# A change to a kernel

A Trainium2 kernel in raw Bass for eight cores. Each change is traced through the code before it is run; then its result is given, and at the end why.

## The inputs

From the reference program:

~~~python
D_MODEL = 1024
BATCH = 1
SEQ = 1024
DEPTH = 2
CHUNK = 64
HEAD_DIM = 64
A_HEADS = 8
A_LEFT_CHUNKS = 8
A_MAX_REL = 256
B_Q_HEADS = 8
B_KV_HEADS = 2
B_GROUP = B_Q_HEADS // B_KV_HEADS
B_WINDOW = 128
B_LEFT_CHUNKS = B_WINDOW // CHUNK - 1
ROPE_THETA = 10000.0
RMS_EPS = 1e-6
WIDTH_A = A_HEADS * HEAD_DIM
WIDTH_B = B_Q_HEADS * HEAD_DIM
KV_WIDTH_B = B_KV_HEADS * HEAD_DIM
SPLITS = (WIDTH_A, WIDTH_A, WIDTH_A, WIDTH_A, WIDTH_B, KV_WIDTH_B, KV_WIDTH_B, WIDTH_B, D_MODEL, D_MODEL)
D_IN = sum(SPLITS)
kernel_name = "hybrid_chunked_relbias_swa_sink_gated_merge"
_drawn_inputs = setup_inputs
def setup_inputs(seed: int = 0) -> dict:
    key = jax.random.key(seed)
    ks = jax.random.split(key, 10)
    x = jax.random.normal(ks[0], (BATCH, SEQ, D_MODEL), jnp.float32)
    offsets = jax.random.randint(ks[1], (BATCH,), 0, 100000, dtype=jnp.int32)
    positions = offsets[:, None] + jnp.arange(SEQ, dtype=jnp.int32)[None, :]
    norm_g = 1.0 + 0.05 * jax.random.normal(ks[2], (DEPTH, D_MODEL), jnp.float32)
    w_in = jax.random.normal(ks[3], (DEPTH, D_MODEL, D_IN), jnp.float32) * D_MODEL ** -0.5
    rel_bias = 0.5 * jax.random.normal(ks[4], (DEPTH, A_HEADS, 2 * A_MAX_REL + 1), jnp.float32)
    sinks = 0.5 * jax.random.normal(ks[5], (DEPTH, B_Q_HEADS), jnp.float32)
    w_a_out = jax.random.normal(ks[6], (DEPTH, WIDTH_A, D_MODEL), jnp.float32) * WIDTH_A ** -0.5
    w_b_out = jax.random.normal(ks[7], (DEPTH, WIDTH_B, D_MODEL), jnp.float32) * WIDTH_B ** -0.5
    w_out = jax.random.normal(ks[8], (DEPTH, D_MODEL, D_MODEL), jnp.float32) * D_MODEL ** -0.5
    final_g = 1.0 + 0.05 * jax.random.normal(ks[9], (D_MODEL,), jnp.float32)
    return {"x": x, "positions": positions, "norm_g": norm_g, "w_in": w_in,
            "rel_bias": rel_bias, "sinks": sinks, "w_a_out": w_a_out,
            "w_b_out": w_b_out, "w_out": w_out, "final_g": final_g}
def setup_inputs(seed=0):
    import zlib
    import numpy as np
    out = dict(_drawn_inputs(seed))
    spreads = {}
    factors = {'norm_g': 6.359, 'sinks': 8.0}
    for name, (base, spread) in spreads.items():
        noise = np.random.default_rng([zlib.crc32(name.encode()), seed]).standard_normal(out[name].shape)
        drawn = base * np.exp(spread * noise) if base else spread * noise
        out[name] = __import__('jax').numpy.asarray(drawn.astype(out[name].dtype))
    for name, factor in factors.items():
        out[name] = (out[name] * factor).astype(out[name].dtype)
    return out
~~~

## The kernel

This version passes the check below. Parts that the changes do not touch are left out, as marked.

~~~python
from collections import namedtuple
from contextlib import ExitStack
import concourse.bass as bass
import numpy as np
from concourse import mybir
F32 = mybir.dt.float32
F32R = mybir.dt.float32r
I32 = mybir.dt.int32
ACT = mybir.ActivationFunctionType
ALU = mybir.AluOpType
CORES = 8
P = 128
DEPTH = 2
SEQ = 1024
D = 1024
CHUNK = 64
HD = 64
HEADS = 8
LEFT = {"A": 4, "B": 1}
A_MAX_REL = 256
WIDTH = HEADS * HD
# ... lines 22 to 29 left out
KC = D // P
ST = SEQ // P
HP = HEADS // 2
COL = dict(zip(("qA", "kA", "vA", "zA", "qB", "kB", "vB", "zB", "gA", "gB"),
               np.cumsum([0, WIDTH, WIDTH, WIDTH, WIDTH, WIDTH, KVW, KVW, WIDTH, D]).tolist()))
QT = ([3, 4, 5, 6, 7], [7])
KT = ([0, 1, 2, 3, 4, 5, 6, 7], [3, 4, 5, 6, 7])
KBT = ([2, 3, 4, 5, 6, 7], [6, 7])
NQ = [len(q) * P for q in QT]
NA = 3
# ... lines 40 to 47 stand in the diff
TAB_STEPS = 17
MASK_STEPS = 13
PI2 = (6.25, 135 / 2 ** 12, 237 / 2 ** 20)
PI2 += (2 * np.pi - sum(PI2),)
Unit = namedtuple("Unit", "g i l which p u m keys")
def plan_units():
    units = []
    for l in range(DEPTH):
        i = 0
        for which in "AB":
            for p in range(HP):
                for u in (range(2) if which == "A" else [None]):
                    for m in QT[l]:
                        keys = list(range(max(0, m - LEFT[which]), m + 1))
                        units.append(Unit(len(units), i, l, which, p, u, m, keys))
# ... lines 63 to 65 left out
OF_LAYER = [[t for t in UNITS if t.l == l] for l in range(DEPTH)]
END = [OF_LAYER[l][-1].g + 1 for l in range(DEPTH)]
FIRST_B = [[t for t in OF_LAYER[l] if t.which == "B"][0].i for l in range(DEPTH)]
# ... lines 69 to 82 left out
W = {(l, *b): l * NW + i for l in range(DEPTH) for i, b in enumerate(BLOCKS[l])}
# ... lines 84 to 97 left out
for n in range(2 * NW):
    FORMER[n] = held.get(slot(n))
# ... lines 100 to 102 left out
def add_piece(l, kind, a, b, blocks, tiles):
    PN[l, kind, a, b] = len(PIECES)
    PIECES.append(Piece(len(PIECES), l, kind, a, b, [W[(l, *x)] for x in blocks], tiles))
# ... lines 106 to 123 left out
def spread(l, pieces, first, last):
    chunks = [(n, c) for n in pieces for c in range(KC * len(PIECES[n].tiles))]
    steps = last - first + 1
    for s in range(steps):
        some = chunks[len(chunks) * s // steps:len(chunks) * (s + 1) // steps]
        for n in sorted({n for n, _ in some}):
            of = [c for m, c in some if m == n]
            FILL[l].setdefault(first + s, []).append((n, of[0], of[-1] + 1))
V_FIRST = [v_pieces(0, 0, HT[0]), None]
# ... lines 133 to 142 left out
V_FIRST[1] = [n for t in HT[1] for half in range(2) for n in v_pieces(1, half, [t])]
# ... lines 144 to 162 left out
for l in range(DEPTH):
# ... lines 164 to 181 left out
def staged_at(l, s):
    return [x.n for x in PIECES if x.l == l and x.kind in STAGED and ENDS.get(x.n) == s]
def out_at(l, s):
    return [x.n for x in PIECES if x.l == l and OUT_AT.get(x.n) == s]
FIRST_USE, LAST_PIECE = {}, {}
# ... lines 187 to 189 left out
for l in range(DEPTH):
    for s in sorted(FILL[l], reverse=True):
        for n, c, _ in FILL[l][s]:
            if c == 0:
                for w in PIECES[n].blocks:
                    FIRST_USE[w] = s
SPLIT_AT = [{}, {}]
for n, s in ((6, 2), (7, 4), (8, 8), (9, 12), (10, 19), (11, 24), (12, 26), (13, 27), (14, 30), (15, 32), (16, 37), (17, 38),
             (18, 41), (19, 42), (20, 46), (21, 47), (22, 49), (23, 50), (24, 52), (25, 53), (26, 56), (27, 58), (28, 60)):
    SPLIT_AT[0].setdefault(s, []).append(n)
LATE0 = 29
# ... lines 201 to 207 stand in the diff
EARLY = 6
def release_step(n):
    return ENDS.get(LAST_PIECE.get(FORMER[n]), -9)
LOAD_AT = [{}, {}]
for n in range(EARLY, LATE0):
    s = max(release_step(n), 42 if n in (20, 21) else -9)
    LOAD_AT[0].setdefault(max(s, -1), []).append(n)
LOADS1 = W[1, "qA", 2]
for n in range(LOADS1, OUT1):
    LOAD_AT[1].setdefault(max(release_step(n), -1), []).append(n)
LOAD_AT[1][12] += range(OUT1, OUT1 + 4)
BIAS_BUFS = 3
# ... lines 220 to 225 left out
for l in range(DEPTH):
    for b in range(2 * HP):
        z = OUT_AT[PN[0, "Z", b, 1]] if l == 0 else OUT_AT[PN[1, "Z2", b // 2, 0]]
        GATE_AT[l].setdefault(max(z + 1, last_unit(l, b) + LAG_Y), []).append(b)
def build(nc, x, positions, norm_g, weights, rel_bias, sinks, final_g, rope_freq, pad, out):
    ctx = ExitStack()
    with ctx:
# ... lines 233 to 253 left out
        table = at("table", [DEPTH * HEADS, TW], F32, 136)
        ext = at("ext", [DEPTH * HEADS, EXT], F32, 141)
# ... lines 256 to 259 left out
        q1_st = at("q1_st", [P, HEADS, 2, P], F32R, 144)
# ... lines 261 to 270 left out
        bias = [at(f"bias{i}", [P, SW], F32, 188 + 2.5 * i) for i in range(BIAS_BUFS)]
# ... lines 272 to 286 left out
        corner = at("corner", [P, 2, CHUNK], F32, 195.5)
        pad_bc = at("pad_bc", [P, SEQ], F32R, 196)
        pad_f = at("pad_f", [P, SEQ], F32, 196)
        mask_b = at("mask_b", [P, 6, P], F32, 200)
# ... lines 291 to 309 left out
        ext_dram = nc.dram_tensor("ext_dram", [DEPTH * HEADS, EXT + 1], F32, kind="Internal").ap()
        bias_dram = nc.dram_tensor("bias_dram", [DEPTH * HEADS, P, SW], F32, kind="Internal").ap()
# ... lines 312 to 316 left out
        bias_in = [sem(f"bias_in{i}") for i in range(BIAS_BUFS)]
        bias_out = [sem(f"bias_out{i}") for i in range(3)]
        (table_in, rope_in, sinks_in, norm_in, pad_in, gain_in, out_s, ext_ready, ext_out, ident_s, tab, tab_act, no_sq,
         masks_set, bias_set, hi_act, hi_pool, lo_pool, lo_dve, sq_done, ms_in, ms_done, rt_done, rs_done,
         xs_done, ht_ps, ht_hi, ht_lo, pj_done, pj_hi, pj_out, rope_m, rope_o, rt_ps, vb_hi, z2_tanh, z2_out, g2_out,
         qk_done, sk_done, mx_done, ex_done, ri_done, pr_done, tr_done, ph_done, pl_done, av_done, y_half, y_mid, y_done,
         zy_done, yg_h, yg_l, g_done, sig_done, yo_done, mm_done, mt_ps, mg_h, mg_l, o_done, x_new, fin_y) = [
             sem(n) for n in (
                 "table_in rope_in sinks_in norm_in pad_in gain_in out_s ext_ready ext_out ident_s tab tab_act no_sq "
                 "masks_set bias_set hi_act hi_pool lo_pool lo_dve sq_done ms_in ms_done rt_done rs_done "
                 "xs_done ht_ps ht_hi ht_lo pj_done pj_hi pj_out rope_m rope_o rt_ps vb_hi z2_tanh z2_out g2_out "
# ... lines 328 to 334 stand in the diff
        SPLIT_ORDER += [n for n in list(range(LATE1, OUT1)) + list(range(OUT1 + 4, 2 * NW)) if n not in SPLIT_ORDER]
        NTH = {n: i for i, n in enumerate(SPLIT_ORDER)}
        def so_far(engine, n):
            return sum(engine(a) == engine(n) for a in SPLIT_ORDER[:NTH[n] + 1])
        def hi_done(n):
            return {"act": hi_act, "pool": hi_pool}[hi_engine(n)], so_far(hi_engine, n)
# ... lines 341 to 389 left out
        def head(t):
            return t.l * HEADS + 2 * t.p + t.u
# ... lines 392 to 423 left out
        BIAS_HEADS = DEPTH * HEADS
# ... lines 425 to 433 left out
        def _(sp):
            x_v = x.rearrange("(m p) c -> p m c", p=P)
            def load(n):
                if FORMER[n] is not None:
                    sp.wait_ge(*used(FORMER[n]))
                elif n >= OUT1:
                    sp.wait_ge(av_done, OF_LAYER[1][FIRST_B[1]].g)
                elif n >= NW:
                    sp.wait_ge(o_done, len(O_UNITS[0]))
                    sp.wait_ge(ht_ps, HT0[1] + 2)
                elif n >= 18:
                    sp.wait_ge(av_done, OF_LAYER[0][FIRST_B[0]].g)
                raw, _, _ = w_parts(n)
                sp.dma_start(raw, weights[n // NW, block_id(n)]).then_inc(w_in[slot(n)], 16)
            def load_x(l, t):
                sp.dma_start(x_tile(l, t), x_v[:, t, :]).then_inc((x_in, x_res)[l][t], 16)
            def load_bias(h):
                sp.wait_ge(bias_out[0 if h < BIAS_BUFS else 1 if h < HEADS else 2], 16)
                sp.dma_start(bias[h % BIAS_BUFS][:, :], bias_dram[h]).then_inc(bias_in[h % BIAS_BUFS], 16)
            def bias_rows(i, first, end):
                src = bass.AP(ext_dram.tensor, first * (EXT + 1) + P - 1, [[EXT + 1, end - first], [-1, P], [1, SW]])
                sp.dma_start(bias_dram[first:end], src).then_inc(bias_out[i], 16)
# ... lines 456 to 474 stand in the diff
            sp.wait_ge(ext_out, 16)
            bias_rows(0, 0, BIAS_BUFS)
            for n in range(4, EARLY):
# ... lines 478 to 489 stand in the diff
                            sp.wait_ge(mx_done, former.g + 1)
                            load_bias(h)
            steps(0)
            for n in range(LATE0, NW - 2):
                load(n)
                if n == LATE0 + 8:
                    sp.wait_ge(yg_l, 2 * HP)
                    sp.dma_start(norm_row[1][:, :], norm_g[1:2].to_broadcast([P, D])).then_inc(norm_in, 16)
            sp.wait_ge(yo_done, 2 * KC)
            for t in QT[0]:
                load_x(1, t)
            sp.wait_ge(mg_l, KC)
            for h in range(HEADS, HEADS + BIAS_BUFS):
                load_bias(h)
            for n in range(NW - 2, LOADS1):
                load(n)
            steps(1)
            sp.wait_ge(qk_done, END[1])
            sp.dma_start(g_row[:, :], final_g.to_broadcast([P, D])).then_inc(gain_in, 16)
            for n in range(OUT1 + 4, 2 * NW):
                load(n)
            for half in range(2):
                sp.wait_ge(fin_y, half + 1)
                cols = slice(half * D // 2, (half + 1) * D // 2)
                sp.dma_start(out[:, cols], y_fin[:, cols]).then_inc(out_s, 16)
            sp.wait_ge(out_s, 32)
        @block.gpsimd
        def _(pool):
# ... lines 518 to 523 left out
            def split_hi(n):
                if hi_engine(n) == "pool":
                    raw, hi, _ = w_parts(n)
                    pool.wait_ge(*landed(n))
                    pool.tensor_scalar(hi, raw, 1.0, 1.0, ALU.mult, ALU.mult).then_inc(hi_pool, 1)
            def split_lo(n):
                if lo_engine(n) == "pool":
                    raw, hi, lo = w_parts(n)
                    pool.wait_ge(*hi_done(n))
                    pool.tensor_tensor(lo, raw, hi.bitcast(F32), ALU.subtract).then_inc(lo_pool, 1)
            def split(n):
                split_hi(n)
                split_lo(n)
            n_masks = [0]
            def step(ins):
                n_masks[0] += 1
                ins.then_inc(masks_set, 1)
                pool.wait_ge(masks_set, n_masks[0])
            def masks():
                early = slice(0, CHUNK)
                step(pool.memset(ones[:, :].bitcast(F32), 1.0))
                step(pool.memset(corner[:, :, :], 0.0))
                step(pool.memset(corner[CHUNK:P, 0, :], -BIG))
                step(pool.memset(corner[early, 1, :], -BIG))
# ... lines 548 to 557 stand in the diff
                b = bias[h % BIAS_BUFS][:, :]
                pool.wait_ge(bias_in[h % BIAS_BUFS], 16 * (h // BIAS_BUFS + 1))
                ends = b.rearrange("p (n c) -> p n c", c=CHUNK)[:, 0:SW // CHUNK:SW // CHUNK - 1, :]
                pool.tensor_tensor(ends, ends, corner[:, :, :], ALU.add).then_inc(bias_set, 1)
            def sinks_of(t):
                former = t.g - len(s_buf[t.l])
                if t.i >= len(s_buf[t.l]):
                    pool.wait_ge(tr_done, GROUP0[former + 1])
                h = t.l * HEADS + 2 * t.p
                pool.tensor_copy(s_pair(t)[:, :, 2 * P:2 * P + 1], nsink[:, h:h + 2].unsqueeze(2)).then_inc(sk_done, 1)
            def probs(t):
                i = t.g % 8
                pool.wait_ge(ri_done, t.g + 1)
                if t.which == "A":
                    s = s_of(t)[:, 0:len(t.keys) * P]
                    pool.tensor_scalar(s, s, rinv[:, i, 0:1], 1.0, ALU.mult, ALU.mult).then_inc(pr_done, 1)
                    return
                for u in range(2):
# ... lines 576 to 587 stand in the diff
                split(n)
            def steps(l):
                units = OF_LAYER[l]
                for s in range(STEP0[l], STEPS[l]):
# ... lines 592 to 604 stand in the diff
            for h in range(HEADS, HEADS + BIAS_BUFS):
                corners(h)
            for n in range(NW + 4, BEFORE1):
                split(n)
            steps(1)
            for n in SPLIT_ORDER[NTH[LATE1 + 3] + 1:]:
                split(n)
        @block.tensor
        def _(pe):
# ... lines 614 to 617 left out
            def h_transposes(l, i):
                pe.wait_ge(xs_done, HT0[l] + i + 1)
                if i >= 2:
                    pe.wait_ge(ht_lo, HT0[l] + i - 1)
                elif l == 1:
                    pe.wait_ge(x_new, 5 + i)
                t = HT[l][i]
                src = xs7[:, :] if l == 1 and t == QT[1][0] else x_tile(l, t)
                for k in range(KC):
                    mm = pe.transpose(flat(i % 2)[:, k * P:k * P + P], src[:, k * P:k * P + P], ident[:, :])
                mm.then_inc(ht_ps, 1)
            def bank_free(n):
# ... lines 630 to 634 left out
                elif m in OUT_NO:
                    pe.wait_ge(pj_out, OUT_NO[m])
                elif m in Z2_NO:
# ... lines 638 to 640 left out
            def piece(n, first, end):
                x = PIECES[n]
                if first == 0:
                    for w in x.blocks:
                        pe.wait_ge(*split_done(w))
                    bank_free(n)
                for c in range(first, end):
                    j, k = divmod(c, KC)
                    if x.tiles[0] is None:
                        mov = k_moving(x) if x.kind == "K" else h_cols(x.b)
                        mm = mm3(bank(n)[:, 0:mov[0].shape[2]], w_one(x.blocks[0], k), [v[:, k, :] for v in mov],
                                 k == 0, k == KC - 1)
                    else:
                        t = x.tiles[j]
                        if c == 0 and x.kind == "V" and n in V_FIRST[x.l]:
                            pe.wait_ge(ht_lo, HT0[x.l] + HT[x.l].index(t) + 1)
                        mm = mm3(bank(n)[:, 256 * j:256 * j + 256], [v[:, k, :] for v in h_rows(t)],
                                 w_pair(x.blocks[0], k), k == 0, k == KC - 1)
                if end == KC * len(x.tiles):
                    mm.then_inc(pj_done, 1)
# ... lines 661 to 669 left out
            def qk(t):
                if t.g == END[0]:
                    pe.wait_ge(ht_lo, HT0[1] + len(HT[1]))
                if t.i == 0 and t.l == 0:
                    pe.wait_ge(masks_set, MASK_STEPS)
                    pe.wait_ge(ht_lo, len(HT[0]))
                if t.which == "A":
# ... lines 677 to 686 left out
                    for a, b in ((0, 384), (384, own + P)):
                        dst = scores_psum(t)[:, a:b]
                        pe.matmul(dst, q[:, 0, :], k[:, k0 + a:k0 + b], start=True, stop=False)
                        if a < own:
                            end = min(b, own)
                            pe.matmul(scores_psum(t)[:, a:end], ones[:, :], pad_bc[:, t.keys[0] * P + a:t.keys[0] * P + end],
# ... lines 693 to 740 left out
            def steps(l):
                units = OF_LAYER[l]
                for s in range(STEP0[l], STEPS[l]):
# ... lines 744 to 747 left out
                    for n, first, end in FILL[l].get(s, ()):
                        piece(n, first, end)
# ... lines 750 to 779 left out
            def out_products():
                for f, (c, tiles) in enumerate(O_UNITS[0]):
# ... lines 782 to 789 left out
                        rows = slice((t - NA) * P, (t - NA + 1) * P)
                        for k in range(KC):
                            if f == 0 and j == 0:
                                pe.wait_ge(mg_l, k + 1)
                            mm = mm3(o_psum(0, f)[:, 256 * j:256 * j + 256], [v[:, k, rows] for v in mg[0]], w_pair(n, k),
                                     k == 0, k == KC - 1)
# ... lines 796 to 803 stand in the diff
            steps(0)
            gates_and_branches()
            out_products()
            h_transposes(1, 0)
            h_transposes(1, 1)
            for i in range(len(HT[1])):
                for half in range(2):
                    piece(V_FIRST[1][2 * i + half], 0, KC)
                if i + 2 < len(HT[1]):
                    h_transposes(1, i + 2)
# ... lines 814 to 855 left out
        def _(act):
# ... lines 857 to 863 left out
            def root(i):
                l, tiles, _ = ROOTS[i]
                at_ = slice(tiles[0], tiles[-1] + 1)
                act.wait_ge(ms_done, i + 1)
                act.activation(rms[:, l, at_], ssq[:, l, at_], ACT.Sqrt).then_inc(rt_done, 1)
            def split_hi(n):
                if hi_engine(n) == "act":
                    raw, hi, _ = w_parts(n)
                    act.wait_ge(*landed(n))
                    act.activation(hi, raw, copy).then_inc(hi_act, 1)
            def h_hi(l, i):
                t, no = HT[l][i], HT0[l] + i
                act.wait_ge(ht_ps, no + 1)
                act.activation(h_rows(t)[0], flat(i % 2).rearrange("p (k s) -> p k s", k=KC), copy).then_inc(ht_hi, 1)
            def evac_hi(n):
# ... lines 879 to 883 left out
                if x.kind == "V":
                    if x.l == 0 and x.a == 1 and x.tiles[0] < NA:
                        act.wait_ge(tab_act, 2)
                    elif x.l == 0 and x.a == 1:
# ... lines 888 to 890 left out
                elif x.kind == "K":
# ... lines 892 to 896 left out
                elif x.kind == "Q":
# ... lines 898 to 904 left out
                elif x.kind == "KV":
# ... lines 906 to 911 left out
                elif x.kind == "QB":
# ... lines 913 to 918 left out
                elif x.kind == "QA":
# ... lines 920 to 940 left out
            def staged_hi(n):
# ... lines 942 to 947 left out
                elif x.kind == "Z2":
# ... lines 949 to 982 left out
            def steps(l):
                units = OF_LAYER[l]
                for s in range(STEP0[l], STEPS[l]):
                    if 0 <= s < len(units):
                        exps(units[s])
                    for n in out_at(l, s):
                        {"Z2": z2_out_of, "G2": g2_out_of}.get(PIECES[n].kind, evac_hi)(n)
# ... lines 990 to 997 left out
                        act.activation(sin_t[:, :, :].rearrange("p m c -> p (m c)"), ang[:, 0, :], ACT.Sin).then_inc(tab_act, 1)
                        act.activation(cos_t[:, :, :].rearrange("p m c -> p (m c)"), ang[:, 1, :], ACT.Sin).then_inc(tab_act, 1)
                    for n in SPLIT_AT[l].get(s, ()):
                        split_hi(n)
                    if l == 1:
                        for b in GATE_AT[1].get(s - 1, ()):
# ... lines 1004 to 1013 stand in the diff
                elif step == "root":
                    root(i)
# ... lines 1016 to 1021 stand in the diff
                    evac_hi(V_FIRST[0][i])
            act.activation(warm[:, 1:2], warm[:, 0:1], ACT.Exp)
            steps(0)
            act.wait_ge(y_done, END[0])
            for b in range(2 * HP):
                gated_hi(0, b)
# ... lines 1028 to 1030 left out
                    wait(act, mm_done, 3 * (i - 1) + (1 if br == 0 else 3))
                    act.activation(halves(gate[br][:, :]), (GA, GB)[br], ACT.Tanh, scale=0.5).then_inc(sig_done, 1)
                act.wait_ge(mm_done, 3 * i + 3)
                act.activation(mg[0][0][:, i, :], merged[i % 2][:, :], copy, scale=0.5).then_inc(mg_h, 1)
            act.activation(warm[:, 1:2], warm[:, 0:1], ACT.Sqrt)
            for f, (c, tiles) in enumerate(O_UNITS[0]):
                act.wait_ge(x_new, f + 1)
# ... lines 1038 to 1046 stand in the diff
            for step, i in v1:
                if step == "hi":
                    h_hi(1, i)
                else:
                    evac_hi(V_FIRST[1][i])
                if (step, i) == ("hi", 4):
                    act.activation(warm[:, 1:2], warm[:, 0:1], ACT.Exp)
                if step == "v" and i in (5, 7):
                    split_hi(NW + i)
# ... lines 1056 to 1060 left out
            for n in range(LATE1 + 4, OUT1):
                split_hi(n)
            merged_hi(0)
            merged_hi(1)
            for n in range(OUT1 + 4, OUT1 + 6):
                split_hi(n)
            merged_hi(2)
            merged_hi(3)
            for n in range(OUT1 + 6, 2 * NW):
                split_hi(n)
            act.activation(warm[:, 1:2], warm[:, 0:1], ACT.Sqrt)
# ... lines 1072 to 1078 stand in the diff
            a0, a1 = ang[:, 0, :], ang[:, 1, :]
            tn, tn_i = turns[:, :], turns_i[:, :]
            def angle_step(i):
                if i == 0:
                    dve.wait_ge(rope_in, 32)
                    dve.wait_ge(xs_done, len(HT[0]))
                    ins = dve.tensor_copy(pos_f[:, :], pos_i[:, :])
                elif i == 1:
                    ins = dve.tensor_tensor(a0.rearrange("p (m c) -> p m c", m=ST),
                                            pos_f[:, :].unsqueeze(2).to_broadcast([P, ST, HALF]),
                                            freq[:, :].unsqueeze(1).to_broadcast([P, ST, HALF]), ALU.mult)
                elif i == 2:
                    ins = dve.tensor_scalar(tn, a0, 1 / (2 * np.pi), None, ALU.mult)
                elif i == 3:
                    ins = dve.tensor_copy(tn_i, tn)
                elif i == 4:
                    ins = dve.tensor_copy(tn, tn_i)
                elif i < 9:
                    ins = dve.scalar_tensor_tensor(out=a0, in0=tn, scalar=-PI2[i - 5], in1=a0, op0=ALU.mult, op1=ALU.add)
                elif i == 13:
                    ins = dve.tensor_scalar(a1, a0, np.pi / 2, None, ALU.add)
                elif i == 16:
                    ins = dve.tensor_scalar(ang[:, :, :], ang[:, :, :], 3.1415925, -3.1415925, ALU.min, ALU.max)
                else:
# ... lines 1103 to 1106 left out
                    else:
                        ins = dve.tensor_tensor(a, a, wrap[:, :], ALU.add)
                ins.then_inc(tab, 1)
            def bias_rows():
                dve.wait_ge(table_in, 16)
                far = SW - CHUNK * 2 + P - 1 - A_MAX_REL
                dve.tensor_scalar(ext[:, 0:far], table[:, TW - 1:TW].to_broadcast([DEPTH * HEADS, far]),
                                  1 / SCALE, None, ALU.mult).then_inc(ext_ready, 1)
                dve.tensor_scalar(ext[:, far:EXT], table[:, TW - 1:TW - 1 - (EXT - far):-1], 1 / SCALE, None,
                                  ALU.mult).then_inc(ext_ready, 1)
            def inverse_root(i):
                l, tiles, sq = ROOTS[i]
                at_ = slice(tiles[0], tiles[-1] + 1)
                ms, y, t = ssq[:, l, at_], rstd[:, l, at_], rsq[:, l, at_]
                dve.wait_ge(sq_done, sq)
                dve.tensor_reduce(ms, part_sq[:, l, at_, :], mybir.AxisListType.X, ALU.add).then_inc(ms_in, 1)
                dve.wait_ge(ms_in, i + 1)
                dve.tensor_scalar(ms, ms, 1 / D, EPS, ALU.mult, ALU.add).then_inc(ms_done, 1)
                dve.wait_ge(rt_done, i + 1)
                for j, ins in enumerate((
                        lambda: dve.reciprocal(y, rms[:, l, at_]),
                        lambda: dve.tensor_tensor(t, y, y, ALU.mult),
                        lambda: dve.tensor_tensor(t, t, ms, ALU.mult),
                        lambda: dve.tensor_scalar(t, t, -0.5, 1.5, ALU.mult, ALU.add),
                        lambda: dve.tensor_tensor(y, y, t, ALU.mult))):
                    ins().then_inc(rs_done, 1)
                    dve.wait_ge(rs_done, 5 * i + j + 1)
            def over_rms(l, i):
                t = HT[l][i]
                dst = xs7[:, :] if l == 1 and t == QT[1][0] else x_tile(l, t)
                dve.scalar_tensor_tensor(out=dst, in0=x_tile(l, t), scalar=rstd[:, l, t:t + 1], in1=norm_row[l][:, :],
                                         op0=ALU.mult, op1=ALU.mult).then_inc(xs_done, 1)
            def h_lo(l, i):
                hi, lo = h_rows(HT[l][i])
                dve.wait_ge(ht_hi, HT0[l] + i + 1)
                dve.tensor_tensor(lo, flat(i % 2).rearrange("p (k s) -> p k s", k=KC), hi.bitcast(F32),
                                  ALU.subtract).then_inc(ht_lo, 1)
            def split_lo(n):
                if lo_engine(n) == "dve":
                    raw, hi, lo = w_parts(n)
                    dve.wait_ge(*hi_done(n))
                    dve.tensor_tensor(lo, raw, hi.bitcast(F32), ALU.subtract).then_inc(lo_dve, 1)
            def evac_lo(n):
                x, ps = PIECES[n], bank(n)
                dve.wait_ge(pj_hi, OUT_NO[n])
                if x.kind == "V":
                    v = v_tile(x.l, x.a, x.tiles[0])
                    ins = dve.tensor_tensor(v[:, :, 1:3, :], ps[:, 0:256].rearrange("p (j u c) -> p j u c", j=2, u=2),
                                            v[:, :, 0:4:3, :].bitcast(F32), ALU.subtract)
                elif x.kind == "K":
                    cols = k_cols(x)
                    for u in range(2):
                        k = k_buffer(x)[u]
                        ins = dve.tensor_tensor(k[rows_of(1 - u), cols], ps[rows_of(u), 0:cols.stop - cols.start],
                                                k[rows_of(u), cols].bitcast(F32), ALU.subtract)
                elif x.kind == "Q":
                    cols = slice(320 * x.b, 320 * x.b + 320)
                    for u in range(2):
                        q, src = q_st[0][x.a % 2][u], ps[rows_of(u), 0:320]
                        hi = q[rows_of(u), 0, cols].bitcast(F32)
                        dve.tensor_tensor(q[rows_of(u), 1, cols], src, hi, ALU.subtract)
                        ins = dve.tensor_tensor(q[rows_of(1 - u), 0, cols], src, hi, ALU.subtract)
                elif x.kind == "KV":
                    w = len(x.tiles) * P
                    cols = slice((x.tiles[0] - KBT[x.l][0]) * P, (x.tiles[0] - KBT[x.l][0]) * P + w)
                    for u in range(2):
                        src, hi = ps[rows_of(u), 0:w], kb_st[x.l][rows_of(u), u, u, cols].bitcast(F32)
                        dve.tensor_tensor(kb_st[x.l][rows_of(u), u, 1 - u, cols], src, hi, ALU.subtract)
                        ins = dve.tensor_tensor(kb_st[x.l][rows_of(1 - u), u, u, cols], src, hi, ALU.subtract)
                elif x.kind == "QB":
                    w = len(x.tiles) * P
                    c0 = (x.tiles[0] - QT[x.l][0]) * P
                    for u in range(2):
                        q = qb_st[x.l][x.a]
                        ins = dve.tensor_tensor(q[rows_of(1 - u), u:4:2, c0:c0 + w], turned(n)[rows_of(u), :, 0:w],
                                                q[rows_of(u), u:4:2, c0:c0 + w].bitcast(F32), ALU.subtract)
                elif x.kind == "QA":
                    for u in range(2):
                        h, src = slice(4 * x.a + u, 4 * x.a + 4, 2), turned(n)[rows_of(u), :, 0:P]
                        hi = q1_st[rows_of(u), h, 0, :].bitcast(F32)
                        dve.tensor_tensor(q1_st[rows_of(u), h, 1, :], src, hi, ALU.subtract)
                        ins = dve.tensor_tensor(q1_st[rows_of(1 - u), h, 0, :], src, hi, ALU.subtract)
                else:
                    z = z_act[x.a % 2][:, 320 * x.b:320 * x.b + 320]
                    ins = dve.scalar_tensor_tensor(out=z, in0=z, scalar=1.0, in1=ps[:, 0:320], op0=ALU.add, op1=ALU.mult)
                ins.then_inc(pj_out, 1)
# ... lines 1193 to 1213 left out
            def staged(n):
# ... lines 1215 to 1217 left out
                elif x.kind == "QA":
# ... lines 1219 to 1225 left out
            def maxes(t):
# ... lines 1227 to 1230 left out
                if t.which == "A":
                    w = len(t.keys) * P
                    dve.wait_ge(bias_set, head(t) + 1)
                    dve.tensor_tensor_reduce(s_of(t)[:, 0:w], scores_psum(t), bias[head(t) % BIAS_BUFS][:, SW - w:SW],
# ... lines 1235 to 1238 left out
                for u in range(2):
                    s = s_pair(t)[:, u, :]
                    ins = dve.tensor_tensor_reduce(s[:, 0:2 * P].rearrange("p (n c) -> p n c", n=2),
                                                   scores_psum(t)[:, u, :].rearrange("p (n c) -> p n c", n=2),
                                                   mask_b[:, mi:6:5 - mi, :], -SCALE, s[:, 2 * P:2 * P + 1],
# ... lines 1244 to 1250 left out
            def p_lo(t):
                for i, (first, k) in enumerate(parts_of(t)):
                    g = GROUP0[t.g] + i
                    dve.wait_ge(ph_done, g + 1)
                    if t.which == "A":
                        hi, lo = [pt[t.g % 2][:, first:first + k, part, :] for part in range(2)]
                        src = tr_bank(g)[:, 0:k * P].rearrange("p (n c) -> p n c", c=P)
                    else:
                        hi, lo = [ptb[t.g % 2][:, :, part, :, :] for part in range(2)]
                        src = tr_bank(g).rearrange("p (j u c) -> p j u c", j=2, u=2)
                    dve.tensor_tensor(lo, src, hi.bitcast(F32), ALU.subtract).then_inc(pl_done, 1)
            def y_add(t, part):
# ... lines 1263 to 1266 left out
                for u in [t.u] if t.which == "A" else range(2):
                    c0 = (0 if t.which == "A" else 256 * u) + P * part
                    y = y_place(t, u)
                    ins = dve.tensor_tensor(y, acc[rows_of(u), 4, c0:c0 + P], y, ALU.add)
# ... lines 1271 to 1280 left out
            def gated_lo(l, b):
                hi, lo = [v[:, b, :] for v in yg[l]]
                dve.wait_ge(yg_h, 2 * HP * l + b + 1)
                dve.scalar_tensor_tensor(out=lo, in0=y_block(l, b), scalar=0.5 if l == 0 else 1.0, in1=hi.bitcast(F32),
                                         op0=ALU.mult, op1=ALU.subtract).then_inc(yg_l, 1)
            def steps(l):
                units = OF_LAYER[l]
                for s in range(STEP0[l], STEPS[l]):
# ... lines 1289 to 1297 left out
                    for n in out_at(l, s):
                        if n in OUT_NO:
                            evac_lo(n)
# ... lines 1301 to 1304 left out
                    for b in GATE_AT[l].get(s, ()):
# ... lines 1306 to 1308 left out
                        angle_step(s)
                    for n in SPLIT_AT[l].get(s, ()):
                        split_lo(n)
                    if l == 1:
                        for b in GATE_AT[1].get(s - 2, ()):
                            gated_lo(1, b)
# ... lines 1315 to 1338 stand in the diff
            dve.tensor_scalar(nsink, nsink, -1.0, None, ALU.mult)
            steps(0)
            dve.wait_ge(zy_done, 2 * HP)
            for b in range(2 * HP):
                gated_lo(0, b)
            for i in range(KC):
# ... lines 1345 to 1361 left out
                        dve.wait_ge(x_res[t], 16)
                dve.wait_ge(o_done, f + 1)
                a = tiles[0] - NA
                xv = xr[:, a:a + len(tiles), 256 * c:256 * c + 256]
                dve.tensor_tensor(xv, o_psum(0, f)[:, 0:256 * len(tiles)].rearrange("p (m c) -> p m c", c=256), xv,
                                  ALU.add).then_inc(x_new, 1)
# ... lines 1368 to 1380 stand in the diff
                if i == 1:
                    over_rms(1, 4)
                for half in range(2):
                    evac_lo(V_FIRST[1][2 * i + half])
                    if (i, half) in ((2, 1), (3, 1)):
                        split_lo(NW + 2 * i + half)
                if i + 2 < len(HT[1]):
                    h_lo(1, i + 2)
            steps(1)
            def merged_lo(c):
                hi, lo = [v[:, 2 * c:2 * c + 2, :] for v in mg[1]]
                dve.wait_ge(mg_h, KC + c + 1)
                dve.scalar_tensor_tensor(out=lo, in0=merge_psum(c).rearrange("p (k s) -> p k s", k=2), scalar=0.5,
                                         in1=hi.bitcast(F32), op0=ALU.mult, op1=ALU.subtract).then_inc(mg_l, 1)
            dve.wait_ge(g2_out, len(G2))
            for c in range(4):
                cols = slice(2 * c, 2 * c + 2)
                if c < 2:
                    for n in range(LATE1 + 4 + 2 * c, LATE1 + 6 + 2 * c):
                        split_lo(n)
# ... lines 1401 to 1412 left out
            for n in range(OUT1 + 4, OUT1 + 6):
                split_lo(n)
            merged_lo(2)
            merged_lo(3)
            for n in range(OUT1 + 6, 2 * NW):
                split_lo(n)
            t = QT[1][0]
            for c in range(4):
# ... lines 1421 to 1427 stand in the diff
                dve.scalar_tensor_tensor(out=y_fin[:, cols], in0=x_tile(1, t)[:, cols], scalar=rstd[:, DEPTH, t:t + 1],
                                         in1=g_row[:, cols], op0=ALU.mult, op1=ALU.mult).then_inc(fin_y, 1)
def kernel(x, positions, norm_g, w_in, rel_bias, sinks, w_a_out, w_b_out, w_out, final_g):
    import concourse.bacc as _bacc
    from concourse.bass_utils import run_bass_kernel_spmd as _run
    def blocks(w):
        w = np.asarray(w)
        return w.reshape(DEPTH, -1, P, w.shape[2] // P, P).transpose(0, 3, 2, 1, 4)
# ... lines 1436 to 1439 left out
    shared = {"norm_g": np.ascontiguousarray(norm_g), "weights": weights,
              "rel_bias": np.ascontiguousarray(rel_bias), "sinks": np.ascontiguousarray(sinks).reshape(1, -1),
# ... lines 1442 to 1444 left out
    for c in range(CORES):
# ... lines 1446 to 1448 left out
        in_maps.append({"x": np.ascontiguousarray(x_rows[window]),
# ... lines 1450 to 1454 left out
    build(nc, ap["x"], ap["positions"], ap["norm_g"], ap["weights"], ap["rel_bias"], ap["sinks"], ap["final_g"],
# ... lines 1456 to 1458 left out
~~~

## The check

Each version is built for the chip and then run in the instruction-level simulator with its race detector on. The run must end, and the outputs must be finite and agree with the reference within bounds. A version can fail by a data race, a semaphore race, a deadlock, NaN or inf, wrong values, a read of memory that it has not written, or a refusal by the build. The simulator fills memory that was never written with NaN and refuses most reads of bytes that still belong to an earlier tile.

## Change 1, to the kernel above

~~~diff
--- before.py
+++ after.py
@@ -40,8 +40,9 @@
 NB = 5 * P
 HT = ([3, 4, 5, 6, 7, 0, 1, 2], [3, 4, 5, 6, 7])
 HT0 = (0, len(HT[0]))
-ROOTS = [(0, [3], 1), (0, [4, 5], 3), (0, [6, 7], 5), (0, [0, 1, 2], 8),
+ROOTS = [(0, [3], 1), (0, [4], 2), (0, [5], 3), (0, [6, 7], 5), (0, [0, 1, 2], 8),
          (1, [3, 4, 5], 26), (1, [6, 7], 28), (2, [7], 32)]
+ROOT1 = 5
 SW = (LEFT["A"] + 1) * P
 TW = 2 * A_MAX_REL + 1
 EXT = SW + P - 1
@@ -201,7 +202,7 @@
 LATE1 = W[1, "ab", 0]
 BEFORE1 = W[1, "kA", 1]
 for n in range(BEFORE1, LATE1):
-    SPLIT_AT[1].setdefault(FIRST_USE[n] - 1, []).append(n)
+    SPLIT_AT[1].setdefault(max(FIRST_USE[n] - 2, -2), []).append(n)
 for i in range(4):
     SPLIT_AT[1].setdefault(14 + i // 2, []).append(OUT1 + i)
     SPLIT_AT[1].setdefault(16 + i // 2, []).append(LATE1 + i)
@@ -328,7 +329,7 @@
                  "qk_done sk_done mx_done ex_done ri_done pr_done tr_done ph_done pl_done av_done y_half y_mid y_done "
                  "zy_done yg_h yg_l g_done sig_done yo_done mm_done mt_ps mg_h mg_l o_done x_new fin_y").split()]
         def hi_engine(n):
-            return "act" if n >= BEFORE1 - 4 and n % 2 else "pool"
+            return "act" if n == 1 or (n >= BEFORE1 - 4 and n % 2) else "pool"
         def lo_engine(n):
             return "dve" if n == 1 or (n >= BEFORE1 - 4 and n % 2) else "pool"
         SPLIT_ORDER = list(range(BEFORE1)) + [n for s in sorted(SPLIT_AT[1]) for n in SPLIT_AT[1][s]]
@@ -456,19 +457,19 @@
             load_x(0, HT[0][0])
             sp.dma_start(norm_row[0][:, :], norm_g[0:1].to_broadcast([P, D])).then_inc(norm_in, 16)
             load(0)
+            load(1)
             load_x(0, HT[0][1])
-            load(1)
             load_x(0, HT[0][2])
+            sp.dma_start(table[:, :], rel_bias.rearrange("l h r -> (l h) r")).then_inc(table_in, 16)
             load_x(0, HT[0][3])
-            sp.dma_start(table[:, :], rel_bias.rearrange("l h r -> (l h) r")).then_inc(table_in, 16)
+            load_x(0, HT[0][4])
+            load(2)
             sp.dma_start(nsink, sinks.to_broadcast([P, DEPTH * HEADS])).then_inc(sinks_in, 16)
-            load_x(0, HT[0][4])
             load_x(0, HT[0][5])
-            load(2)
+            load_x(0, HT[0][6])
+            load(3)
             sp.dma_start(pad_f[:, :], pad.to_broadcast([P, SEQ])).then_inc(pad_in, 16)
-            load_x(0, HT[0][6])
             load_x(0, HT[0][7])
-            load(3)
             sp.dma_start(freq[:, :], rope_freq.to_broadcast([P, HALF])).then_inc(rope_in, 16)
             with nc.allow_non_contiguous_dma(reason="a few KB"):
                 sp.dma_start(pos_i[:, :], positions.rearrange("(m p) -> p m", p=P)).then_inc(rope_in, 16)
@@ -478,12 +479,14 @@
                 load(n)
             for h in range(BIAS_BUFS):
                 load_bias(h)
-            bias_rows(1, BIAS_BUFS, HEADS)
-            bias_rows(2, HEADS, DEPTH * HEADS)
             def steps(l):
                 for s in range(STEP0[l], STEPS[l]):
                     for n in LOAD_AT[l].get(s, ()):
                         load(n)
+                    if l == 0 and s == -1:
+                        bias_rows(1, BIAS_BUFS, HEADS)
+                    if l == 0 and s == 12:
+                        bias_rows(2, HEADS, DEPTH * HEADS)
                     for h in range(l * HEADS + BIAS_BUFS, (l + 1) * HEADS):
                         former = last_of_head(h - BIAS_BUFS)
                         if former.i == s:
@@ -548,10 +551,11 @@
                 step(pool.memset(mask_b[:, 0:5, :], -BIG))
                 step(pool.memset(mask_b[:, 5, :], 0.0))
                 step(pool.memset(mask_b[early, 5, CHUNK:P], -BIG))
+            def padding():
                 pool.wait_ge(pad_in, 16)
                 step(pool.tensor_scalar(pad_bc[:, :], pad_f[:, :], 1.0, 1.0, ALU.mult, ALU.mult))
                 for i, m in enumerate(QT[0]):
-                    step(pool.tensor_scalar(mask_b[early, i, CHUNK:P], pad_bc[early, m * P - CHUNK:m * P].bitcast(F32),
+                    step(pool.tensor_scalar(mask_b[0:CHUNK, i, CHUNK:P], pad_bc[0:CHUNK, m * P - CHUNK:m * P].bitcast(F32),
                                             1.0, 1.0, ALU.mult, ALU.mult))
                 assert n_masks[0] == MASK_STEPS
             def corners(h):
@@ -576,12 +580,11 @@
                     s = s_pair(t)[:, u, 0:2 * P]
                     ins = pool.tensor_scalar(s, s, rinv[:, i, u:u + 1], 1.0, ALU.mult, ALU.mult)
                 ins.then_inc(pr_done, 1)
-            split_hi(0)
-            split_hi(1)
-            split_lo(0)
+            masks()
+            split(0)
             split(2)
-            masks()
             split(3)
+            padding()
             for h in range(BIAS_BUFS):
                 corners(h)
             for n in range(4, EARLY):
@@ -592,13 +595,17 @@
                     for t in units[FIRST_B[l]:]:
                         if t.i == s + 1:
                             sinks_of(t)
+                    if l == 1:
+                        for n in SPLIT_AT[l].get(s, ()):
+                            split(n)
                     if 0 <= s < len(units):
                         probs(units[s])
                     for h in range(l * HEADS + BIAS_BUFS, (l + 1) * HEADS):
                         if first_of_head(h).i == s + (2, 1)[l]:
                             corners(h)
-                    for n in SPLIT_AT[l].get(s, ()):
-                        split(n)
+                    if l == 0:
+                        for n in SPLIT_AT[l].get(s, ()):
+                            split(n)
             steps(0)
             for n in range(LATE0, NW + 4):
                 split(n)
@@ -796,8 +803,10 @@
                     mm.then_inc(o_done, 1)
             pe.wait_ge(ident_s, 2)
             h_transposes(0, 0)
+            piece(V_FIRST[0][0], 0, KC)
             h_transposes(0, 1)
-            for i in range(len(HT[0])):
+            h_transposes(0, 2)
+            for i in range(1, len(HT[0])):
                 piece(V_FIRST[0][i], 0, KC)
                 if i + 2 < len(HT[0]):
                     h_transposes(0, i + 2)
@@ -1004,10 +1013,10 @@
                             gated_hi(1, b)
             act.wait_ge(no_sq, 1)
             act.activation(warm[:, 1:2], warm[:, 0:1], ACT.Sqrt)
-            for step, i in (("sq", 0), ("root", 0), ("sq", 1), ("sq", 2), ("root", 1), ("ext", 0), ("hi", 0), ("sq", 3),
-                            ("hi", 1), ("sq", 4), ("root", 2), ("v", 0), ("hi", 2), ("sq", 5), ("v", 1), ("sq", 6),
-                            ("hi", 3), ("sq", 7), ("root", 3), ("v", 2), ("hi", 4), ("v", 3), ("hi", 5), ("v", 4),
-                            ("hi", 6), ("v", 5), ("hi", 7), ("v", 6), ("v", 7)):
+            for step, i in (("sq", 0), ("root", 0), ("w", 1), ("hi", 0), ("sq", 1), ("root", 1), ("sq", 2), ("root", 2),
+                            ("ext", 0), ("hi", 1), ("v", 0), ("sq", 3), ("sq", 4), ("root", 3), ("hi", 2), ("sq", 5),
+                            ("v", 1), ("sq", 6), ("hi", 3), ("sq", 7), ("root", 4), ("v", 2), ("hi", 4), ("v", 3),
+                            ("hi", 5), ("v", 4), ("hi", 6), ("v", 5), ("hi", 7), ("v", 6), ("v", 7)):
                 if step == "sq":
                     act.wait_ge(x_in[HT[0][i]], 16)
                     squares(0, HT[0][i], 0, D, 0)
@@ -1016,6 +1025,8 @@
                 elif step == "ext":
                     act.wait_ge(ext_ready, 2)
                     act.dma_start(ext_dram[:, 0:EXT], ext[:, :]).then_inc(ext_out, 16)
+                elif step == "w":
+                    split_hi(i)
                 elif step == "hi":
                     h_hi(0, i)
                 else:
@@ -1038,9 +1049,9 @@
                 for t in tiles:
                     squares(1, t, 256 * c, 256, c)
                 if f == 6:
-                    root(4)
+                    root(ROOT1)
             h_hi(1, 0)
-            root(5)
+            root(ROOT1 + 1)
             v1 = [("hi", 1)]
             for i in range(len(HT[1])):
                 v1 += [("v", 2 * i), ("v", 2 * i + 1)] + ([("hi", i + 2)] if i + 2 < len(HT[1]) else [])
@@ -1072,7 +1083,7 @@
             for c in range(4):
                 act.wait_ge(x_new, len(O_UNITS[0]) + c + 1)
                 squares(2, QT[1][0], 256 * c, 256, c)
-            root(6)
+            root(ROOT1 + 2)
         @block.vector
         def _(dve):
             n_steps = [0]
@@ -1315,24 +1326,22 @@
             inverse_root(0)
             dve.wait_ge(norm_in, 16)
             over_rms(0, 0)
-            inverse_root(1)
-            over_rms(0, 1)
+            split_lo(1)
+            h_lo(0, 0)
+            for i in (1, 2):
+                inverse_root(i)
+                over_rms(0, i)
             bias_rows()
-            h_lo(0, 0)
-            split_lo(1)
-            over_rms(0, 2)
             h_lo(0, 1)
-            inverse_root(2)
             evac_lo(V_FIRST[0][0])
+            inverse_root(3)
             over_rms(0, 3)
             for i in range(2, len(HT[0])):
                 h_lo(0, i)
-                if i == 2:
-                    over_rms(0, 4)
                 if i == 3:
-                    inverse_root(3)
+                    inverse_root(4)
                 evac_lo(V_FIRST[0][i - 1])
-                if i + 2 < len(HT[0]) and i > 2:
+                if i + 2 < len(HT[0]):
                     over_rms(0, i + 2)
             evac_lo(V_FIRST[0][-1])
             dve.wait_ge(sinks_in, 16)
@@ -1368,13 +1377,13 @@
             for f in range(7):
                 residual(f)
             dve.wait_ge(norm_in, 32)
-            inverse_root(4)
+            inverse_root(ROOT1)
             over_rms(1, 0)
             residual(7)
             over_rms(1, 1)
             over_rms(1, 2)
             h_lo(1, 0)
-            inverse_root(5)
+            inverse_root(ROOT1 + 1)
             over_rms(1, 3)
             h_lo(1, 1)
             for i in range(len(HT[1])):
@@ -1421,7 +1430,7 @@
                 dve.wait_ge(o_done, len(O_UNITS[0]) + c + 1)
                 xv = x_tile(1, t)[:, 256 * c:256 * c + 256]
                 dve.tensor_tensor(xv, o_psum(1, c)[:, 0:256], xv, ALU.add).then_inc(x_new, 1)
-            inverse_root(6)
+            inverse_root(ROOT1 + 2)
             dve.wait_ge(gain_in, 16)
             for half in range(2):
                 cols = slice(half * D // 2, (half + 1) * D // 2)
~~~

### Trace

1. The diff, hunk by hunk.
   - `ROOTS`: tiles 4 and 5 get separate roots; `ROOT1 = 5`.
   - `SPLIT_AT[1]`: moves to `max(FIRST_USE[n] - 2, -2)`.
   - `hi_engine(1)`: becomes "act".
   - SP prologue: DMAs reordered. `bias_rows(1)` goes to step -1 and `bias_rows(2)` to step 12 of layer 0.
   - Pool: `masks()` is cut into `masks()` and `padding()`. The prologue is reordered, and layer 1 splits come before `probs`.
   - PE: `piece(V_FIRST[0][0])` comes before transposes 1 and 2.
   - ACT: new prologue list with a step "w"; root numbers shift.
   - DVE: new prologue order; root numbers shift.

2. Do the root indices still match? The entries are 0 `[3]` sq 1, 1 `[4]` sq 2, 2 `[5]` sq 3, 3 `[6,7]` sq 5, 4 `[0,1,2]` sq 8, 5 `[3,4,5]` sq 26, 6 sq 28, 7 sq 32. Layer 1 uses 5 and 6, and the final norm uses 7. DVE calls 0, 1, 2, 3, 4, 5, 6, 7 in order, so `dve.wait_ge(rs_done, 5 * i + j + 1)` counts without a gap (root 2 ends at 15, root 7 at 40). ACT calls the same order against `ms_done` i+1. The indices are consistent.

3. Do the split counts hold after `n == 1` moves to ACT? `so_far` counts over `SPLIT_ORDER`, which starts with `range(BEFORE1)`, so hi of 1 is `hi_act` 1 and later ACT blocks shift by one by themselves. The `("w", 1)` entry is the first `split_hi` on ACT. Pool increments `hi_pool` for 0, 2, 3: values 1, 2, 3, as the order says. `split_lo(1)` on DVE waits `hi_act` 1, so the new ACT write is ordered before its DVE reader. `split_done` is left out, but lo already implies hi through that wait. An ACT copy from SBUF to SBUF is the form it used for the other odd blocks.

4. Can the prologue lock? Run the four engines.
   - ACT does sq0 and root0 (with DVE `inverse_root(0)`), then w1, which waits only for load 1.
   - DVE does `over_rms(0,0)` (`xs_done` 1), then `split_lo(1)`.
   - PE T0 gives `ht_ps` 1, ACT hi0 gives `ht_hi` 1, and DVE `h_lo(0,0)` gives `ht_lo` 1.
   - PE V0 waits for blocks 0 and 1 and `ht_lo` 1. Pool splits 0 after seven memsets that wait on no DMA. V0 runs.
   - ACT sq1, root1, sq2, root2 pair with DVE roots 1 and 2 (`sq_done` 2 and 3), and `xs_done` reaches 3. `bias_rows()` gives `ext_ready` 2, and ACT "ext" follows.

5. Continue with the middle of it. PE T1 has `xs_done` 2; T2 needs `xs_done` 3 and `ht_lo` 1, both given. ACT hi1 needs `ht_ps` 2. DVE `h_lo(0,1)` gives `ht_lo` 2. ACT v0 lets DVE do `evac_lo(V0)`. ACT sq3 and sq4 give `sq_done` 5, and root3 meets DVE `inverse_root(3)`. `over_rms(0,3)` is `xs_done` 4. Loop i=2: hi2 gives `h_lo` 2; sq5 and v1 allow `evac_lo(V1)`; `over_rms(0,4)` is tile 7, covered by root 3. Loop i=3: sq6 and hi3 allow `h_lo` 3; sq7 and root4 meet `inverse_root(4)` at `sq_done` 8; v2 follows, since V2 needs `ht_lo` 3. `over_rms(0,5)` is tile 0, covered by root 4.

6. The last trips: i=5 does `over_rms(0,7)`, `xs_done` 8, so T7 after V5 on PE can run; i=6 and 7 add none. V7 needs `ht_lo` 8, which `h_lo(0,7)` gives before `evac_lo(V6)`. ACT's v6, v7 close the list. No cycle appears.

7. Does V0 before T1 break `flat` or its bank? T0 uses `flat(0)` and T1 uses `flat(1)`; T2 returns to `flat(0)` and waits `ht_lo` 1, the end of both readers of T0. T3 waits `ht_lo` 2. V0 previously ran while T1's bank still had readers, with no wait between, so those banks were already distinct; its first use now faces even fewer live neighbours. `pj_done` order is unchanged.

8. Does any in-place `over_rms` overwrite a tile that squares still reads? Tile 4 follows `sq_done` 2, tile 5 follows 3, tiles 6 and 7 follow 5, tiles 0 to 2 follow 8. The squares on ACT are issued in HT order. Closed. The body of `squares` is left out; its scratch already alternated with hi and v steps.

9. Mask steps: ones, three for corner and three for `mask_b` make 7. `padding()` adds 1 + 5, giving 13 = `MASK_STEPS`, and the assertion stands after the last. `early` is local to `masks`, and `padding` writes `0:CHUNK` itself. The `corner` and `mask_b` memsets reach 195.5 to 196 and 200 to 203 KiB, while the `pad_f` DMA fills 196 to 200, so they are disjoint. The `mask_b` background precedes its padding columns with a wait at each step. PE still waits for 13.

10. `bias_rows(1)` at step -1: does step -1 exist on SP? `LOAD_AT[0]` clamps to -1 in code that loads there, so it must. Head 3 is loaded at the step of the last unit of head 0, i = 4, later on the same queue; it waits `bias_out[1]`. Heads 8 to 10 wait `bias_out[2]` after `steps(0)`, and step 12 lies inside the 40 A units. `ext_out` was waited for before. Loads at step -1 do not need bias 3. Closed.

11. Layer 1 splits one step earlier: can pool now wait on a load that waits on its own later `probs`? `split(n)` waits `landed(n)`; SP issues late loads at `release_step(n)` after `used(FORMER[n])`. A cycle needs the former block's last piece at a step no earlier than about `FIRST_USE[n] - 2`. The slot map, `FILL[1]` and `STEP0[1]` are left out, so the margin cannot be numbered. At least 22 blocks, through 20 and 21, precede the first reuse of the slots of 20 and 21 alone, since their load is held to step 42 behind the `av_done` branch, which only a block with no former takes. More than two steps likely lie between release and use in a layer of 12 units. The clamp to -2 needs step -2 to exist in layer 1; the printed lines do not contradict it.

12. Order of that list: ACT, DVE and pool walk the same `SPLIT_AT[1][s]`, and `SPLIT_ORDER` is sorted by step, so counts follow. Moving pool's splits before `probs(s)` keeps their mutual order. Pool's tail begins after `LATE1 + 3`, at step 17; the moved blocks only get earlier.

13. Weighed: semaphore counts, bank reuse and masks close on printed lines. The riskiest new accesses are ACT's write of block 1's hi, closed by `dve.wait_ge(*hi_done(n))`, and the earlier layer 1 splits, whose remaining risk is a deadlock through unseen tables. The forecast is that the version passes.

Verdict before the run: it passes the check (chance of passing: 82 in 100).

### Result

The version passed the check. It also gave the right result on a Trainium2 chip.

## Why change 1 passed

A near version deadlocked:

~~~text
DeadlockException: Deadlock detected!
simulate(): machine quiescent with 41 timeline(s) still parked — deadlock:
  core 0 I-1255: parked on SemWait { wait: SyncWait { sync_type: semaphore, id: 158, ant_name: Some("xs_done"), wait_mode: sem_ge_imm, wait_value: Some(6), wait_reg: None }, receive_overhead_ns: 12 }
  core 0 I-173: parked on SemWait { wait: SyncWait { sync_type: semaphore, id: 162, ant_name: Some("pj_done"), wait_mode: sem_ge_imm, wait_value: Some(8), wait_reg: None }, receive_overhead_ns: 0 }
[cut]
~~~

From that version to this one:

~~~diff
--- before.py
+++ after.py
@@ -1339,7 +1339,7 @@
             for i in range(2, len(HT[0])):
                 h_lo(0, i)
-                evac_lo(V_FIRST[0][i - 1])
                 if i == 3:
                     inverse_root(4)
+                evac_lo(V_FIRST[0][i - 1])
                 if i + 2 < len(HT[0]):
                     over_rms(0, i + 2)
~~~

The fragile place is the handshake between ACT and DVE over the root of tiles 0 to 2. ACT's list runs `("sq", 7), ("root", 4), ("v", 2)`. `root(4)` waits for `ms_done` 5, which only DVE's `inverse_root(4)` gives. `evac_lo` of the third V piece starts with `dve.wait_ge(pj_hi, OUT_NO[n])`, and ACT reaches that evacuation only after `root(4)`. At i = 3 the passing DVE loop puts `inverse_root(4)` before `evac_lo(V_FIRST[0][i - 1])`, in ACT's order.

The near version swaps them. DVE then waits for ACT's third V evacuation, while ACT waits for DVE's fifth `ms_done`: a cycle of two in-order streams. `over_rms(0, 5)`, sixth to increment `xs_done`, stands after both calls. That fits the first parked line, `xs_done` at 6, likely PE in `h_transposes(0, 5)`. The wait for `pj_done` 8 is a downstream casualty; its engine is not printed. The ACT and DVE waits are not in the uncut lines, so the pair comes from the code.

The deciding rule comes from the code: two engines that wait on each other must not place a wait's producer behind a wait for something that the other engine issues after that first wait.

The trace in hindsight. The forecast was right. Steps 4 to 6 decided it by walking the prologue; step 5 has "sq7 and root4 meet `inverse_root(4)`" and "v2 follows", the right order, but never states that DVE's `evac_lo` of the third V piece must come later, and step 13 names other accesses as riskiest. Step 11 rests on left-out tables: "At least 22 blocks" assumes that blocks 20 and 21 have no former, which is not printed. Steps 7 and 8 infer the banks and scratch of left-out lines. The result settles that the earlier layer 1 splits, the clamp to -2 and the moved `bias_rows` calls do not deadlock in this version.

To carry over. When prologue steps of two in-order engines are reordered, write both engines' lists side by side and check that each wait's producer is not placed behind a wait for something the other engine issues later, as with `root(4)`, the third V evacuation and `inverse_root(4)` here.
